# A change to a kernel

A Trainium2 kernel in raw Bass. Each change is traced through the code before it is run; then its result is given, and at the end why.

## The inputs

From the reference program:

~~~python
D_MODEL = 1024
BATCH = 1
SEQ = 1024
DEPTH = 1
DEC_BATCH = 1
DEC_SEQ = 512
PAST_LEN = 128
HEAD_DIM = 64
NA_HEADS = 8
WG_HEADS = 8
WG_KV_HEADS = 2
WG_GROUP = WG_HEADS // WG_KV_HEADS
NA_WIDTH = NA_HEADS * HEAD_DIM
WG_WIDTH = WG_HEADS * HEAD_DIM
WG_KV_WIDTH = WG_KV_HEADS * HEAD_DIM
MIX_WIDTH = NA_WIDTH + WG_WIDTH
IN_WIDTH = 3 * NA_WIDTH + WG_WIDTH + 2 * WG_KV_WIDTH
D_FF = -(-8 * D_MODEL // (3 * 256)) * 256
GRID_W = 64
NA_WIN_ROWS = 8
NA_WIN_COLS = 16
N_META = 16
WINDOW = 128
BLOCK = 128
T5_BUCKETS = 32
T5_MAX_DIST = 128
EPS = 1e-6
NEG_INF = -1e30
SPLITS = (NA_WIDTH, 2 * NA_WIDTH, 3 * NA_WIDTH, 3 * NA_WIDTH + WG_WIDTH,
          3 * NA_WIDTH + WG_WIDTH + WG_KV_WIDTH)
kernel_name = "hybrid_na_swa_encoder"
_drawn_inputs = setup_inputs
def setup_inputs(seed: int = 0) -> dict:
    key = jax.random.key(seed)
    ks = jax.random.split(key, 20)
    f32 = jnp.float32
    def nrm(k, shape, scale):
        return jax.random.normal(k, shape, f32) * scale
    def gain(k, shape):
        return 1.0 + 0.02 * jax.random.normal(k, shape, f32)
    return {
        "x_prompt": nrm(ks[0], (BATCH, SEQ, D_MODEL), 1.0),
        "x_sample": nrm(ks[1], (DEC_BATCH, DEC_SEQ, D_MODEL), 1.0),
        "meta_tokens": nrm(ks[2], (N_META, D_MODEL), 1.0),
        "t5_table": nrm(ks[3], (T5_BUCKETS, WG_HEADS), 0.1),
        "norm1_g": gain(ks[4], (DEPTH, D_MODEL)),
        "w_in": nrm(ks[5], (DEPTH, D_MODEL, IN_WIDTH), D_MODEL ** -0.5),
        "qn_a_g": gain(ks[6], (DEPTH, HEAD_DIM)),
        "kn_a_g": gain(ks[7], (DEPTH, HEAD_DIM)),
        "rpb_a": nrm(ks[8], (DEPTH, NA_HEADS, 2 * NA_WIN_ROWS - 1, 2 * NA_WIN_COLS - 1), 0.1),
        "qn_b_g": gain(ks[9], (DEPTH, HEAD_DIM)),
        "kn_b_g": gain(ks[10], (DEPTH, HEAD_DIM)),
        "sink_b": nrm(ks[11], (DEPTH, WG_HEADS), 0.5),
        "outn_a_g": gain(ks[12], (DEPTH, NA_WIDTH)),
        "outn_b_g": gain(ks[13], (DEPTH, WG_WIDTH)),
        "w_out": nrm(ks[14], (DEPTH, MIX_WIDTH, D_MODEL), MIX_WIDTH ** -0.5),
        "norm2_g": gain(ks[15], (DEPTH, D_MODEL)),
        "w_gate": nrm(ks[16], (DEPTH, D_MODEL, D_FF), D_MODEL ** -0.5),
        "w_up": nrm(ks[17], (DEPTH, D_MODEL, D_FF), D_MODEL ** -0.5),
        "w_down": nrm(ks[18], (DEPTH, D_FF, D_MODEL), D_FF ** -0.5),
    }
def setup_inputs(seed=0):
    import zlib
    import numpy as np
    out = dict(_drawn_inputs(seed))
    spreads = {}
    factors = {'qn_a_g': 4.822,
     'kn_a_g': 5.285,
     'qn_b_g': 4.968,
     'kn_b_g': 4.933,
     'sink_b': 8.0,
     'outn_a_g': 15.765,
     'outn_b_g': 15.586,
     'norm2_g': 5.117,
     't5_table': 3.443,
     'rpb_a': 3.094}
    for name, (base, spread) in spreads.items():
        noise = np.random.default_rng([zlib.crc32(name.encode()), seed]).standard_normal(out[name].shape)
        drawn = base * np.exp(spread * noise) if base else spread * noise
        out[name] = __import__('jax').numpy.asarray(drawn.astype(out[name].dtype))
    for name, factor in factors.items():
        out[name] = (out[name] * factor).astype(out[name].dtype)
    return out
~~~

## The kernel

This version passes the check below. Parts that the changes do not touch are left out, as marked.

~~~python
from contextlib import ExitStack
import numpy as np
import concourse.bass as bass
from concourse import mybir
F32 = mybir.dt.float32
F32R = mybir.dt.float32r
ALU = mybir.AluOpType
ACT = mybir.ActivationFunctionType
P = 128
D = 1024
KT = D // P
SEG = 512
NSEG = 3
NA = 8
HD = 64
META = 16
# ... lines 17 to 20 left out
EPS = 1e-6
WIN = 384
MK = META + 2
KEYS = MK + WIN
SLOTS = NA + 4
SEG_TILES = SEG // P
GEO = {"prompt": (16, 8), "sample": (8, 16)}
NT = {"prompt": 8, "sample": 4}
SEGS = {"prompt": (0, 1), "sample": (2,)}
PAD_A = 32
LEN_A = 800
LEN_BM = 144
LEN_B = 656
REL_M = 271
REL_B = 767
LEN_T5 = REL_M + REL_B
# ... lines 37 to 45 left out
def hybrid_encoder_layer(nc, x_prompt, x_sample, meta_tokens, t5_table, norm1_g, w_in, qn_a_g, kn_a_g,
# ... lines 47 to 57 left out
        return nc.alloc_sbuf_tensor_at(name, list(shape), dtype, offset=BASE + offset)
# ... lines 59 to 71 left out
    eps = r("eps", [P, 1])
# ... lines 73 to 91 left out
    t5_sb = s("t5_sb", [32, NA])
    bucket = s("bucket", [32, LEN_T5])
    band = s("band", [NA, LEN_T5])
    line_b = s("line_b", [NA, LEN_T5])
    xt, g1 = [], []
# ... lines 97 to 102 left out
    wraw = [s(f"wraw{i}", [P, KT, P]) for i in range(2)]
# ... lines 104 to 119 left out
    bias = [s(f"bias{i}", [P, 3, KEYS]) for i in range(2)]
# ... lines 121 to 132 left out
    woh, wol = s("woh", [P, KT, D], F32R), s("wol", [P, KT, D], F32R)
    woraw = [s(f"woraw{i}", [P, D]) for i in range(2)]
    msh = [s(f"msh{i}", [P, KT, P], F32R) for i in range(2)]
    msl = [s(f"msl{i}", [P, KT, P], F32R) for i in range(2)]
    junk2 = s("junk2", [P, D])
    osq = s("osq", [P, KT, P])
    osum = [s(f"osum{i}", [P, 2, P]) for i in range(2)]
    y_at = END - BASE - 12 * D * 4
    y_at -= y_at % 32
    assert s.offset <= y_at
    y = at("y", [P, 12, D], F32, y_at)
    s = Region(small)
    h2h, h2l = s("h2h", [P, KT, NSEG * SEG], F32R), s("h2l", [P, KT, NSEG * SEG], F32R)
    ffn_at = s.offset
    graw, uraw, draw = (s(n, [P, KT, P]) for n in ("graw", "uraw", "draw"))
    gh, gl, uh, ul, dh, dl = (s(n, [P, KT, P], F32R) for n in ("gh", "gl", "uh", "ul", "dh", "dl"))
    s2 = Region(s.offset)
    xn = [s2(f"xn{i}", [P, D]) for i in range(2)]
    g2 = s2("g2", [P, D])
    act_f = s("act_f", [P, NSEG * SEG])
    acth, actl = s("acth", [P, NSEG * SEG], F32R), s("actl", [P, NSEG * SEG], F32R)
    assert s.offset <= y_at
    line_a_dram = nc.dram_tensor("line_a_dram", [6, NA, LEN_A], F32, kind="Internal").ap()
    line_b_dram = nc.dram_tensor("line_b_dram", [3, NA, LEN_B], F32, kind="Internal").ap()
    table_a = nc.dram_tensor("table_a", [2, 3, NA, P, WIN], F32, kind="Internal").ap()
    table_b = nc.dram_tensor("table_b", [3, NA, P, KEYS], F32, kind="Internal").ap()
    with ExitStack() as ctx:
        bank = [ctx.enter_context(nc.psum_tensor(f"bank{i}", [P, 512], F32)) for i in range(8)]
        def sem(name):
            return ctx.enter_context(nc.semaphore(name))
        phase_done = sem("phase_done")
        passed = {e.engine: sem(f"passed_{n}") for e, n in
                  ((nc.vector, "vector"), (nc.gpsimd, "gpsimd"), (nc.tensor, "tensor"),
# ... lines 166 to 176 stand in the diff
        rms_done = sem("rms_done")
        rinv_done = sem("rinv_done")
        xn_done = sem("xn_done")
        turned = sem("turned")
        turned_hi = sem("turned_hi")
        turned_lo = sem("turned_lo")
        w_in_sem = [sem(f"w_in{i}") for i in range(2)]
        w_hi = sem("w_hi")
        w_lo = sem("w_lo")
# ... lines 186 to 264 left out
        def wait(eng, s, v):
            if not isinstance(v, int) or v > 0:
                eng.wait_ge(s, v)
        def waits_apart(eng, *waits):
            for s, v in waits:
                wait(eng, s, v)
            eng.sem_inc(passed[eng.engine], 1)
        def phase_end(eng, k):
            eng.drain().then_inc(phase_done, 1)
            eng.wait_ge(phase_done, 5 * k)
        def product(pe, out, lhs, rhs, start, stop):
            pe.matmul(out, lhs[0], rhs[0], start=start, stop=False, skip_group_check=True)
            pe.matmul(out, lhs[0], rhs[1], start=False, stop=False, skip_group_check=True)
            return pe.matmul(out, lhs[1], rhs[0], start=False, stop=stop, skip_group_check=True)
# ... lines 279 to 285 stand in the diff
        def norm_tiles(g):
            first = 0 if g == 0 else 5 + 4 * (g - 1)
            src = x_of["sample"] if g == 2 else x_of["prompt"]
            t0 = 0 if g == 2 else g * SEG
            tiles = [(first + i, P, i * P, src[t0 + i * P:t0 + (i + 1) * P, :]) for i in range(4)]
            if g == 0:
                tiles.append((first + 4, META, SEG, meta_tokens[:, :]))
            return tiles
        def pairs(eng, body):
            body(0, "q", 0)
            with eng.Fori(1, 4) as i:
                body(i, "q", i)
            with eng.Fori(0, 4) as i:
                body(i + 4, "kv", i)
            body(8, "kvb", 0)
        def columns(kind, slot, i):
            if kind == "q":
                return i * P + (0 if slot == 0 else 1536)
            if kind == "kv":
                return i * P + (512 if slot == 0 else 1024)
            return 2048 if slot == 0 else 2176
        def normed_number(g, kind, slot, i):
            return 13 * g + (2 * i + slot if kind == "q" else i + 8 if kind == "kv" else 12)
        def v_number(g, kind, i):
            return 5 * g + (i if kind == "kv" else 4)
        def units(g, kind, slot):
            u = [(0, SEG, bank[slot], bank[4 + slot])]
            if g == 0 and kind != "q":
                u.append((SEG, META, bank[2 + slot], bank[5]))
            return u
        def v_turns(g, kind):
            v = raw[1]
            if kind == "kvb" or g == 2:
                return [(v[:, t * P:(t + 1) * P], P, bank[6], t * P) for t in range(4)]
            return [(v[:, t * 64:(t + 1) * 64], 64, bank[6 + t // 4], (t % 4) * P) for t in range(8)]
        def v_dests(g, kind, i):
            c = 4 * P if kind == "kvb" else i * P
            out = []
            if kind == "kvb":
                t0 = 0 if g == 2 else 4 * g
                parts = [(bank[6], 0, P, t0)]
            elif g == 2:
                parts = [(bank[6], 0, P, 0)]
            else:
                parts = [(bank[6 + j], 64 * g, 64, 4 * j) for j in range(2)]
            for b, p0, rows, t0 in parts:
                src = b[0:rows, :].rearrange("p (t f) -> p t f", f=P)
                dst = [v[p0:p0 + rows, t0:t0 + 4, bass.ds(c, P)] for v in (vh, vl)]
# ... lines 334 to 353 left out
        class Att:
# ... lines 355 to 368 left out
            def q_parts(self, p, hh):
                rows = slice(64 * hh, 64 * hh + 64)
                out = []
                for j, g in enumerate(SEGS[self.seq]):
                    chunk = p + (0 if self.group == "A" else 4)
                    src = qm[rows, g, bass.ds(chunk, 1), :]
                    if self.group == "B":
                        src = src.rearrange("p o c -> p (o c)")
                        dst = [q[rows, j * SEG:(j + 1) * SEG] for q in self.qs[hh]]
                    else:
                        src = src.rearrange("p o (r t c) -> p (o t) r c", t=self.nt, c=self.cols)
                        dst = [q[rows, :].rearrange("p (t r c) -> p t r c", t=self.nt,
# ... lines 381 to 410 left out
            def o_parts(self, p, hh):
# ... lines 412 to 414 left out
                for half in range(self.nt // 4):
# ... lines 416 to 421 left out
                    for j, g in enumerate(SEGS[self.seq]):
                        dst = qm[rows, g, chunk, :].rearrange("p o (r t c) -> p (o t) r c", r=8, c=self.cols)
                        out.append((o[:, :, 8 * j:8 * j + 8, :], dst[:, 4 * half:4 * half + 4]))
                return out
            def v_of(self, p, hh):
                col = (p * 2 + hh) * HD if self.group == "A" else (p // 2) * HD + 512
                return [v[:, 0:self.nt, bass.ds(col, HD)] for v in (vh, vl)]
            def v_stage(self, hh):
                first = 4 * hh if self.seq == "sample" else 0
                return [v[:, first:first + self.nt, :] for v in (vsh, vsl)]
            def bias_load(self, p, hh):
                h = p * 2 + hh
                if self.group == "B":
                    return bias[hh][:, :, :], table_b[:, bass.ds(h, 1)].rearrange("k o p c -> (o p) k c")
                src = table_a[0 if self.seq == "prompt" else 1]
                return bias_rows[:, :, :], src[:, bass.ds(h, 1)].rearrange("k o p c -> (o p) k c")
        def bias_count(a, p, hh):
            return 16 * ((5 if hh == 0 else 4) * a + p + 1)
        def steps(eng, at_, step):
# ... lines 441 to 445 left out
            with eng.Fori(1, 4) as p:
# ... lines 447 to 457 left out
        def mix_tile(i, slot):
            flat = qm[:, :, :, :].rearrange("p g k c -> p g (k c)")
            seg = flat[:, bass.ds(i // 2, 1), :].rearrange("p o (k c) -> p (o k) c", k=KT)
            return seg[:, :, bass.ds((i % 2) * 2 * P + slot * P, P)]
        def wrapped(p):
            return p % 4
        UP_BANKS = [bank[5], bank[3], bank[4]]
        def down_bank(t, half):
            return [bank[3], bank[4], bank[6], bank[7]][2 * (t % 2) + half]
# ... lines 467 to 473 stand in the diff
                    for hh in range(2):
                        sp.dma_start(gains[64 * hh:64 * hh + 64, j:j + 1],
                                     g_.rearrange("a d -> d a")).then_inc(const_in, 16)
                sp.dma_start(sink[:, :], sink_b.broadcast_to((P, NA))).then_inc(const_in, 16)
                sp.dma_start(block[:, :], c_block).then_inc(const_in, 16)
# ... lines 479 to 487 stand in the diff
                    R, W = GEO[seq]
                    nt = NT[seq]
                    for k in range(3):
                        t = (0, 1, nt - 1)[k]
                        shift = (base_of_tile(t, nt) - t) * W
                        if seq == "sample":
                            c0, n = -15, 31
                        else:
                            c0, n = (-15, 24) if k == 2 else (-8, 24)
                        off = PAD_A + (R - 1 - 7) * 3 * W + c0 - shift
                        row = 8 * (3 * q + k)
                        dst = line_a[row:row + 8, off:off + 15 * 3 * W]
# ... lines 500 to 506 stand in the diff
                    m0 = P if k == 0 else 0
# ... lines 508 to 554 stand in the diff
                def room(p, hh):
                    if A.group == "A":
                        sp.wait_ge(bias_ready, 9 * (a // 2) + 2 * p + hh + 2)
                    else:
                        sp.wait_ge(maxed, A.tile(p, hh, A.nt - 1) + 1)
                load(0, 0)
                if A.group == "A":
                    room(0, -1)
                load(0, 1)
                with sp.Fori(0, 3) as p:
                    for hh in range(2):
                        room(p, hh)
                        load(p + 1, hh)
                room(3, 0)
# ... lines 569 to 585 stand in the diff
            for k in range(KT):
                wait(sp, wo_lo, k - 1)
                sp.dma_start(woraw[k % 2][:, :], w_out[0, k * P:(k + 1) * P, :]).then_inc(wo_in[k % 2], 16)
            sp.dma_start(y[:, 8:12, :], x_of["sample"].rearrange("(t p) d -> p t d", p=P)).then_inc(y_in, 16)
            phase_end(sp, END_OF["mix"])
            sp.dma_start(g2[:, :], norm2_g.broadcast_to((P, D))).then_inc(g2_in, 16)
            phase_end(sp, END_OF["mnorm"])
            gate_cols = w_gate[0].rearrange("(k p) c -> p k c", p=P)
            up_cols = w_up[0].rearrange("(k p) c -> p k c", p=P)
            def ffn_loads(f, first):
                for dst, src, s_in, s_free in ((graw, gate_cols[:, :, bass.ds(f * P, P)], gate_in, gate_lo),
                                               (uraw, up_cols[:, :, bass.ds(f * P, P)], up_in, up_lo)):
                    if not first:
                        sp.wait_ge(s_free, f)
                    sp.dma_start(dst[:, :, :], src).then_inc(s_in, 16)
                if not first:
                    sp.wait_ge(down_lo, f)
                sp.dma_start(draw[:, :, :].rearrange("p k c -> p (k c)"),
                             w_down[0, bass.ds(f * P, P), :]).then_inc(down_in, 16)
            ffn_loads(0, True)
            with sp.Fori(1, NF) as f:
                ffn_loads(f, False)
            for t in range(12):
                sp.wait_ge(y_add, 24 * (NF - 1) + 2 * t + 2)
                out = y_of["prompt"][t * P:(t + 1) * P, :] if t < 8 else y_of["sample"][(t - 8) * P:(t - 7) * P, :]
                sp.dma_start(out, y[:, t, :]).then_inc(stored, 16)
            sp.wait_ge(stored, 16 * 12)
# ... lines 613 to 619 stand in the diff
                        pool.wait_ge(w_hi, 18 * g + it * 2 + slot + 1)
                        pool.tensor_tensor(wl[slot][:, :, :], wraw[slot][:, :, :], f32(wh[slot][:, :, :]),
                                           ALU.subtract).then_inc(w_lo, 1)
                def body(it, kind, i):
# ... lines 624 to 629 stand in the diff
                A = Att(a)
                nt = A.nt
                if A.group == "A":
                    pool.wait_ge(att_const, 16 * (a // 2 + 1))
# ... lines 634 to 639 left out
                def masks(p, hh):
                    if A.group == "B":
                        return
                    pool.wait_ge(bias_in[hh], bias_count(a, p, hh))
                    for k in range(3):
                        b_, r_, m_ = (x.rearrange(order, k=3, c=A.cols) for x, order in (
                            (bias[hh][:, k, MK:KEYS], "p (k r c) -> p k r c"),
                            (bias_rows[:, k, :], "p (r k c) -> p k r c"),
                            (mask_a[:, k, :], "p (k r c) -> p k r c")))
                        op = pool.tensor_tensor(b_, r_, m_, ALU.add)
# ... lines 650 to 654 left out
                def step(p, hh, t, now, before):
# ... lines 656 to 673 left out
                    if now and t == nt - 1:
                        h = A.head(p, hh)
                        waits_apart(pool, (o_done, h))
                        col = (p * 2 + hh) * HD if A.group == "A" else (p // 2) * HD + 512
                        for src, dst in ((vmh, bdh), (vml, bdl)):
                            v = f32(src[:, bass.ds(col, HD)]).rearrange("p (o d) -> p o d", o=1)
                            own = block[:, 0:nt].rearrange("p (t o) -> p t o", o=1)
                            op = pool.tensor_tensor(
                                dst[:, 0:nt * HD].rearrange("p (t d) -> p t d", d=HD),
                                v.broadcast_to((P, nt, HD)), own.broadcast_to((P, nt, HD)), ALU.mult)
                        op.then_inc(vm_ready, 1)
                        if hh == 1:
                            pool.wait_ge(vm_ready, h + 1)
                            stage(p + 1, 1)
# ... lines 688 to 698 stand in the diff
            for k in range(1, KT, 2):
                pool.wait_ge(wo_lo, k)
                pool.wait_ge(wo_hi, k + 1)
                pool.tensor_tensor(wol[:, k, :], woraw[k % 2][:, :], f32(woh[:, k, :]), ALU.subtract
                                   ).then_inc(wo_lo, 1)
            with pool.Fori(0, 6) as i:
# ... lines 705 to 708 left out
            phase_end(pool, END_OF["mix"])
            phase_end(pool, END_OF["mnorm"])
# ... lines 711 to 713 left out
                    pool.wait_ge(s_hi, f + 1)
                    pool.tensor_tensor(lo[:, :, :], rw[:, :, :], f32(hi[:, :, :]), ALU.subtract).then_inc(s_lo, 1)
            with pool.Fori(0, NF) as f:
# ... lines 717 to 723 stand in the diff
                    for b in range(2):
                        act.wait_ge(turned, 2 * m + b + 1)
                        src = bank[2 * (m % 2) + b][:, 0:4 * rows].rearrange("p (k c) -> p k c", c=rows)
                        act.activation(hth[:, 4 * b:4 * b + 4, c0:c0 + rows], src, ACT.Copy
                                       ).then_inc(turned_hi, 1)
                for k, (m, rows, c0, _) in enumerate(tiles):
                    act.wait_ge(x_in[m % 3], 16 * (m // 3 + 1))
                    act.activation(junk1[0:rows, :], xt[g][m % 3][0:rows, :], ACT.Square,
                                   accum_out=ssq[0:rows, m:m + 1]).then_inc(ss_done, 1)
                    act.wait_ge(ss_done, m + 1)
                    act.activation(rms[0:rows, m:m + 1], ssq[0:rows, m:m + 1], ACT.Sqrt, bias=eps[0:rows, :],
                                   scale=1.0 / D).then_inc(rms_done, 1)
# ... lines 736 to 741 stand in the diff
                if free:
                    act.wait_ge(mm_done, 18 * g + it * 2 + slot - 1)
# ... lines 744 to 751 stand in the diff
                    for slot in range(2):
                        us = units(g, kind, slot)
                        if kind != "kvb":
                            weight_hi(g, it + 1, slot, True)
                        else:
                            act.wait_ge(mm_done, 18 * g + it * 2 + slot + 1)
                        wait(act, normed, j0 - 1 if kind == "q" and slot == 0 and not isinstance(i, int) else j0)
                        if slot in normed_slots:
                            for u0, w, b, _ in us:
# ... lines 761 to 763 left out
                        else:
                            act.wait_ge(v_turned, v_number(g, kind, i))
                            src, dst = us[0][2][:, 0:SEG], raw[1][:, 0:SEG]
                            if kind == "kv":
                                W = 16 if g == 2 else 8
                                src = src.rearrange("p (r t c) -> p t r c", r=8, c=W)
                                dst = dst.rearrange("p (t r c) -> p t r c", r=8, c=W)
                            op = act.activation(dst, src, ACT.Copy)
                            if g == 0:
                                src = us[1][2][:, 0:META].rearrange("p (o c) -> p o c", o=1)
                                op = act.activation(vtm[:, :].rearrange("p (o c) -> p o c", o=8),
                                                    src.broadcast_to((P, 8, META)), ACT.Copy)
                            op.then_inc(v_copied, 1)
                    for slot in normed_slots:
# ... lines 778 to 780 left out
                        for u0, w, _, mb in units(g, kind, slot):
                            op = act.activation(rt[slot][:, u0:u0 + w], mb[:, 0:w], ACT.Sqrt, bias=eps[:, :])
                        op.then_inc(root_done, 1)
                    if kind != "q":
                        act.wait_ge(v_turned, v_number(g, kind, i) + 1)
                        for src, hi, _ in v_dests(g, kind, i):
                            op = act.activation(hi, src, ACT.Copy)
                        if g == 0:
                            c = 4 * P if kind == "kvb" else i * P
                            op = act.activation(vmh[:, bass.ds(c, P)], bank[5][:, 0:P], ACT.Copy)
                        op.then_inc(v_hi, 1)
                        act.wait_ge(normed, j0 + 1)
                        for x, hi, _, _ in k_parts(g, kind, i):
# ... lines 794 to 797 left out
            def attention(a):
# ... lines 799 to 808 left out
                def step(p, hh, t, now, before):
                    if now:
# ... lines 811 to 813 left out
                        act.activation(x, x, ACT.Exp, bias=negm[:, hh, t:t + 1], scale=-1.0,
                                       accum_out=lsum[:, hh, t:t + 1]).then_inc(expd, 1)
                    b = back(A, p, hh, t, 2, now, before)
                    if b:
# ... lines 818 to 822 left out
                        ago = 1 if A.seq == "prompt" else 2
                        wait(act, pv_done, m - b[2] + last_block - ago * nt + 1)
                        act.activation(A.pt_out(b[1], b[2])[0],
                                       bank[2 + b[2] % 2][:, 0:WIN].rearrange("p (k c) -> p k c", c=P), ACT.Copy
                                       ).then_inc(p_hi, 1)
                    if t == 2 and before:
# ... lines 829 to 831 left out
                        act.activation(pmh[0:rows, :], bank[2][0:rows, WIN:WIN + P], ACT.Copy).then_inc(m_hi, 1)
                    if t == A.last and before:
                        hp = head_before(p, hh)
                        waits_apart(act, (o_done, A.head(*hp) + 1))
                        for src, dst in A.o_parts(*hp):
                            op = act.activation(dst, src, ACT.Copy)
                        op.then_inc(o_out, 1)
                    if now and t == 3:
                        h = A.tile(p, hh, 0)
                        waits_apart(act, (pv_done, h if A.seq == "prompt" else h - nt))
                        for dst, src in zip(A.v_stage(hh), A.v_of(p, hh)):
                            op = act.activation(dst, src, ACT.Copy)
                        op.then_inc(v_staged, 1)
                    if now and t == 2 and hh == 1:
                        stage(p + 1, 0)
                    if now and t == nt - 1 and hh == 1:
# ... lines 848 to 856 stand in the diff
            project(2)
            for a in (2, 3):
                attention(a)
# ... lines 860 to 865 left out
            def mix_hi(i, slot, first=False):
# ... lines 867 to 875 left out
                act.activation(group_rms[slot][:, :], bank[6][:, 0:2], ACT.Sqrt, bias=eps[:, :], scale=2.0 / D
                               ).then_inc(o_root, 1)
            def mix_ss(i, slot, first=False):
# ... lines 879 to 882 left out
                act.activation(junk2[:, :], y[:, bass.ds(tile_, 1), :].rearrange("p o c -> p (o c)"), ACT.Square,
                               accum_out=ssq[:, bass.ds(tile_, 1)]).then_inc(y_ss, 1)
# ... lines 885 to 889 left out
            with act.Fori(2, 6) as i:
# ... lines 891 to 896 left out
            act.activation(rms[:, 0:12], ssq[:, 0:12], ACT.Sqrt, bias=eps[:, :], scale=1.0 / D).then_inc(y_root, 1)
            phase_end(act, END_OF["mix"])
            with act.Fori(0, 6) as i:
                for slot in range(2):
                    for b in range(2):
                        act.wait_ge(turned2, i * 4 + slot * 2 + b + 1)
                        src = bank[2 * slot + b][:, :].rearrange("p (k c) -> p k c", c=P)
                        act.activation(h2h[:, 4 * b:4 * b + 4, bass.ds(i * 2 * P + slot * P, P)], src, ACT.Copy
                                       ).then_inc(turned2_hi, 1)
            phase_end(act, END_OF["mnorm"])
# ... lines 907 to 912 left out
            def ffn(f, first, last):
                split_hi(uraw, uh, up_in, up_mm, None if first else f * 3, f, up_hi)
                for u in range(3):
# ... lines 916 to 918 left out
                    act.activation(act_f[:, u * SEG:(u + 1) * SEG], bank[u][:, :], ACT.Silu
# ... lines 920 to 929 left out
            ffn(0, True, False)
            with act.Fori(1, NF - 1) as f:
                ffn(f, False, False)
# ... lines 933 to 951 stand in the diff
                def evac(m, rows, c0):
                    for b in range(2):
                        dve.wait_ge(turned_hi, 2 * m + b + 1)
                        src = bank[2 * (m % 2) + b][:, 0:4 * rows].rearrange("p (k c) -> p k c", c=rows)
                        sl = (slice(None), slice(4 * b, 4 * b + 4), slice(c0, c0 + rows))
                        dve.tensor_tensor(htl[sl], src, f32(hth[sl]), ALU.subtract).then_inc(turned_lo, 1)
                for k, (m, rows, c0, _) in enumerate(tiles):
                    dve.wait_ge(rms_done, m + 1)
                    dve.reciprocal(rms[0:rows, m:m + 1], rms[0:rows, m:m + 1]).then_inc(rinv_done, 1)
                    dve.wait_ge(rinv_done, m + 1)
                    x = xt[g][m % 3][0:rows, :]
                    dve.scalar_tensor_tensor(out=x, in0=x, scalar=rms[0:rows, m:m + 1], in1=g1[g][0:rows, :],
                                             op0=ALU.mult, op1=ALU.mult).then_inc(xn_done, 1)
# ... lines 965 to 970 stand in the diff
                def body(it, kind, i):
                    for slot in (0, 1) if kind == "q" else (0,):
                        j = normed_number(g, kind, slot, i)
                        us = units(g, kind, slot)
                        dve.wait_ge(root_done, j + 1)
                        for u0, w, _, _ in us:
                            op = dve.reciprocal(rt[slot][:, u0:u0 + w], rt[slot][:, u0:u0 + w])
                        op.then_inc(recip_done, 1)
                        dve.wait_ge(recip_done, j + 1)
                        for u0, w, _, _ in us:
                            if kind == "q":
                                out = qm[:, g, bass.ds(i + 4 * slot, 1), :].rearrange("p o c -> p (o c)")
                                gain = gains[:, 2 * slot:2 * slot + 1]
                            else:
                                out = rt[slot][:, u0:u0 + w]
                                gain = gains[:, 1:2] if kind == "kv" else gains[:, 3:4]
                            op = dve.scalar_tensor_tensor(out=out, in0=raw[slot][:, u0:u0 + w], scalar=gain,
                                                          in1=rt[slot][:, u0:u0 + w], op0=ALU.mult, op1=ALU.mult)
                        op.then_inc(normed, 1)
                    if kind != "q":
                        dve.wait_ge(v_hi, v_number(g, kind, i) + 1)
                        for src, hi, lo in v_dests(g, kind, i):
                            op = dve.tensor_tensor(lo, src, f32(hi), ALU.subtract)
                        if g == 0:
                            c = 4 * P if kind == "kvb" else i * P
                            op = dve.tensor_tensor(vml[:, bass.ds(c, P)], bank[5][:, 0:P],
                                                   f32(vmh[:, bass.ds(c, P)]), ALU.subtract)
                        op.then_inc(v_lo, 1)
                        dve.wait_ge(k_hi, v_number(g, kind, i) + 1)
                        for x, _, lo, native in k_parts(g, kind, i):
                            op = dve.tensor_tensor(lo, x, f32(native), ALU.subtract)
                        op.then_inc(k_lo, 1)
                pairs(dve, body)
                phase_end(dve, END_OF[f"proj{g}"])
            def attention(a):
                A = Att(a)
                nt = A.nt
                if A.group == "A":
# ... lines 1009 to 1017 left out
                def biases(p, hh):
                    if A.group == "B":
# ... lines 1020 to 1022 left out
                        dve.memset(bias[hh][:, :, META + 1:MK], MASKED).then_inc(bias_full, 1)
# ... lines 1024 to 1033 left out
                def step(p, hh, t, now, before):
# ... lines 1035 to 1040 left out
                    if now:
# ... lines 1042 to 1045 left out
                        dve.tensor_tensor_reduce(logit[:, t % 4, :], bank[t % 2][:, 0:KEYS],
                                                 bias[hh][:, kind_of_tile(t, nt), :], -1.0, 3e38,
                                                 ALU.add, ALU.min, negm[:, hh, t:t + 1]).then_inc(maxed, 1)
# ... lines 1049 to 1079 left out
            for k in range(0, KT, 2):
                wait(dve, wo_lo, k)
# ... lines 1082 to 1085 left out
            with dve.Fori(0, 6) as i:
                for slot in range(2):
                    dve.wait_ge(o_sq, i * 2 + slot + 1)
                    dve.tensor_reduce(osum[slot][:, :, :], osq[:, :, :].rearrange("p (g k) c -> p g c k", g=2),
                                      mybir.AxisListType.X, ALU.add).then_inc(o_sum, 1)
# ... lines 1091 to 1093 left out
                    for half in range(2):
# ... lines 1095 to 1097 left out
                        for group in range(2):
# ... lines 1099 to 1103 left out
                            op.then_inc(mix_add if group else mix_part, 1)
# ... lines 1105 to 1108 left out
            def evac2(i, slot):
                for b in range(2):
                    dve.wait_ge(turned2_hi, i * 4 + slot * 2 + b + 1)
                    src = bank[2 * slot + b][:, :].rearrange("p (k c) -> p k c", c=P)
                    c = bass.ds(i * 2 * P + slot * P, P)
                    dve.tensor_tensor(h2l[:, 4 * b:4 * b + 4, c], src, f32(h2h[:, 4 * b:4 * b + 4, c]),
                                      ALU.subtract).then_inc(turned2_lo, 1)
            def normed2(i, slot, first):
# ... lines 1117 to 1119 left out
                dve.scalar_tensor_tensor(out=xn[slot][:, :],
                                         in0=y[:, bass.ds(tile_, 1), :].rearrange("p o c -> p (o c)"),
                                         scalar=rms[:, bass.ds(tile_, 1)], in1=g2[:, :],
# ... lines 1123 to 1125 left out
            with dve.Fori(1, 6) as i:
# ... lines 1127 to 1131 left out
            phase_end(dve, END_OF["mnorm"])
            def add_down(f):
                for t in range(12):
                    for half in range(2):
                        dve.wait_ge(down_mm, f * 24 + 2 * t + half + 1)
                        yt = y[:, t, half * 512:half * 512 + 512]
                        dve.tensor_tensor(yt, down_bank(t, half)[:, :], yt, ALU.add).then_inc(y_add, 1)
# ... lines 1139 to 1151 left out
            with dve.Fori(1, NF) as f:
                ffn(f, False)
            add_down(NF - 1)
# ... lines 1155 to 1166 stand in the diff
                    for b in range(2):
                        wait(pe, turned_lo, 2 * (m - 2) + b + 1)
                        for k in range(4):
                            c = (4 * b + k) * P
# ... lines 1171 to 1176 stand in the diff
                def products(it, kind, i, slot):
                    pe.wait_ge(w_lo, 18 * g + it * 2 + slot + 1)
                    for u0, w, b, _ in units(g, kind, slot):
# ... lines 1180 to 1184 left out
                def after(kind, i, slot, first=False):
                    if kind == "q" or slot == 0:
# ... lines 1187 to 1193 left out
                        for u0, w, _, mb in units(g, kind, slot):
# ... lines 1195 to 1197 left out
                    else:
                        v = v_number(g, kind, i)
                        waits_apart(pe, (v_copied, v + 1), (v_lo, v))
                        for src, rows, b, c0 in v_turns(g, kind):
                            op = pe.transpose(b[0:rows, c0:c0 + P], src, ident[:, :])
                        if g == 0:
                            pe.wait_ge(root_done, normed_number(g, kind, 0, i) + 1)
                            op = pe.transpose(bank[5][:, 0:P], vtm[:, :], ident[:, :])
                        op.then_inc(v_turned, 1)
                def pair(it, kind, i, before, first=False):
                    products(it, kind, i, 0)
                    if before:
                        after(*before, 1)
                    products(it, kind, i, 1)
                    after(kind, i, 0, first)
                pair(0, "q", 0, None, True)
                with pe.Fori(1, 4) as i:
                    pair(i, "q", i, ("q", i - 1))
                pair(4, "kv", 0, ("q", 3))
                with pe.Fori(1, 4) as i:
                    pair(i + 4, "kv", i, ("kv", i - 1))
# ... lines 1219 to 1221 left out
            def attention(a):
# ... lines 1223 to 1225 left out
                def step(p, hh, t, now, before):
                    if now:
# ... lines 1228 to 1231 left out
                        wait(pe, maxed, n - 1)
# ... lines 1233 to 1240 left out
                    if b:
                        m = A.tile(*b)
                        pe.wait_ge(scaled, m + 1)
                        wait(pe, p_lo, m - 1)
# ... lines 1245 to 1258 left out
                    if b:
                        blocks = [x for x in range(nt) if A.tiles_of_block(x)[-1] == b[2]]
                        v = A.v_stage(b[1])
                        for x in blocks:
                            pe.wait_ge(p_lo, A.tile(*b) + 1)
                            if x == 0:
                                pe.wait_ge(v_staged, A.head(b[0], b[1]) + 1)
                                wait(pe, o_out, A.head(b[0], b[1]) - 1)
# ... lines 1267 to 1365 left out
def shape_constants():
# ... lines 1367 to 1371 left out
    for q, seq in enumerate(("prompt", "sample")):
        R, W = GEO[seq]
# ... lines 1374 to 1391 left out
    bucket = (np.arange(32)[:, None] == idx[None, :]).astype(np.float32)
    band = np.zeros((NA, LEN_T5), np.float32)
# ... lines 1394 to 1409 left out
        args.append(nc.dram_tensor(name, a.shape, mybir.dt.from_np(a.dtype), kind="ExternalInput").ap())
# ... lines 1411 to 1415 left out
~~~

## The check

Each version is built for the chip and then run in the instruction-level simulator with its race detector on. The run must end, and the outputs must be finite and agree with the reference within bounds. A version can fail by a data race, a semaphore race, a deadlock, NaN or inf, wrong values, a read of memory that it has not written, or a refusal by the build. The simulator fills memory that was never written with NaN and refuses most reads of bytes that still belong to an earlier tile.

## Change 1, to the kernel above

~~~diff
--- before.py
+++ after.py
@@ -166,11 +166,14 @@
                    (nc.scalar, "scalar"))}
         const_in = sem("const_in")
         line_in = sem("line_in")
+        t5_in = sem("t5_in")
+        eps_ready = sem("eps_ready")
         line_zero = sem("line_zero")
         line_mm = sem("line_mm")
         line_sum = sem("line_sum")
         line_out = sem("line_out")
-        table_out = sem("table_out")
+        table_a_out = [sem(f"table_a_out{q}") for q in range(2)]
+        table_b_out = sem("table_b_out")
         x_in = [sem(f"x_in{i}") for i in range(3)]
         g_in = sem("g_in")
         ss_done = sem("ss_done")
@@ -279,7 +282,7 @@
         def f32(ap):
             return ap.bitcast(F32)
         END_OF = {}
-        order = ["setup", "norm0", "proj0", "norm1", "proj1", "att0", "att1",
+        order = ["norm0", "proj0", "norm1", "proj1", "att0", "att1",
                  "norm2", "proj2", "att2", "att3", "mix", "mnorm"]
         for i, name in enumerate(order):
             END_OF[name] = i + 1
@@ -467,7 +470,34 @@
         blk = ctx.enter_context(nc.Block())
         @blk.sync
         def _(sp):
+            def norm_first(g):
+                for m, rows, _, src in norm_tiles(g)[:3]:
+                    sp.dma_start(xt[g][m % 3][0:rows, :], src).then_inc(x_in[m % 3], 16)
+                sp.dma_start(g1[g][:, :], norm1_g.broadcast_to((P, D))).then_inc(g_in, 16)
+            def norm_rest(g):
+                for m, rows, _, src in norm_tiles(g)[3:]:
+                    sp.wait_ge(turned, 2 * (m - 3) + 2)
+                    sp.dma_start(xt[g][m % 3][0:rows, :], src).then_inc(x_in[m % 3], 16)
+            w_in_cols = w_in[0].rearrange("(k p) c -> p k c", p=P)
+            def weight_load(kind, slot, i):
+                sp.dma_start(wraw[slot][:, :, :], w_in_cols[:, :, bass.ds(columns(kind, slot, i), P)]
+                             ).then_inc(w_in_sem[slot], 16)
+            def first_weights(g):
+                for slot in range(2):
+                    weight_load("q", slot, 0)
+            def weight_loads(g):
+                def load(it, kind, i):
+                    for slot in range(2):
+                        sp.wait_ge(w_lo, 18 * g + it * 2 + slot - 1)
+                        weight_load(kind, slot, i)
+                with sp.Fori(1, 4) as i:
+                    load(i, "q", i)
+                with sp.Fori(0, 4) as i:
+                    load(i + 4, "kv", i)
+                load(8, "kvb", 0)
             with nc.allow_non_contiguous_dma("bias rows of 31 and per-head gains"):
+                norm_first(0)
+                first_weights(0)
                 sp.dma_start(ident[:, :], c_ident).then_inc(const_in, 16)
                 sp.dma_start(head_mean[:, :], c_head_mean).then_inc(const_in, 16)
                 for j, g_ in enumerate((qn_a_g, kn_a_g, qn_b_g, kn_b_g)):
@@ -479,9 +509,11 @@
                 for j, g_ in enumerate((outn_a_g, outn_b_g)):
                     sp.dma_start(out_gain[:, 4 * j:4 * j + 4], g_.rearrange("a (k p) -> p (a k)", p=P)
                                  ).then_inc(const_in, 16)
-                sp.dma_start(t5_sb[:, :], t5_table).then_inc(line_in, 16)
-                sp.dma_start(bucket[:, :], c_bucket).then_inc(line_in, 16)
-                sp.dma_start(band[:, :], c_band).then_inc(line_in, 16)
+                sp.dma_start(t5_sb[:, :], t5_table).then_inc(t5_in, 16)
+                sp.dma_start(bucket[:, :], c_bucket).then_inc(t5_in, 16)
+                sp.dma_start(band[:, :], c_band).then_inc(t5_in, 16)
+                norm_rest(0)
+                phase_end(sp, END_OF["norm0"])
                 sp.wait_ge(line_zero, 1)
                 n_a = 0
                 for q, seq in enumerate(("prompt", "sample")):
@@ -500,7 +532,7 @@
                         dst = dst.rearrange("p (a b) -> p a b", b=3 * W)[:, :, 0:n]
                         sp.dma_start(dst, rpb_a[0, :, :, c0 + 15:c0 + 15 + n]).then_inc(line_in, 16)
                         n_a += 1
-                sp.wait_ge(line_in, 16 * (3 + n_a))
+                sp.wait_ge(line_in, 16 * n_a)
                 sp.dma_start(line_a_dram.rearrange("a h l -> (a h) l"), line_a[:, :]).then_inc(line_out, 16)
                 sp.wait_ge(line_sum, 1)
                 for k in range(3):
@@ -508,47 +540,18 @@
                     b0 = REL_M + (256, 128, 0)[k]
                     sp.dma_start(line_b_dram[k, :, 0:LEN_BM], line_b[:, m0:m0 + LEN_BM]).then_inc(line_out, 16)
                     sp.dma_start(line_b_dram[k, :, LEN_BM:LEN_BM + 511], line_b[:, b0:b0 + 511]).then_inc(line_out, 16)
+                weight_loads(0)
                 sp.wait_ge(line_out, 16 * 7)
-            phase_end(sp, END_OF["setup"])
-            def norm_loads(g):
-                sp.dma_start(g1[g][:, :], norm1_g.broadcast_to((P, D))).then_inc(g_in, 16)
-                for m, rows, _, src in norm_tiles(g):
-                    wait(sp, turned, 2 * (m - 3) + 2)
-                    sp.dma_start(xt[g][m % 3][0:rows, :], src).then_inc(x_in[m % 3], 16)
-                phase_end(sp, END_OF[f"norm{g}"])
-            def lay_out_a(q):
-                R, W = GEO["prompt" if q == 0 else "sample"]
-                for c in range(W):
-                    src = line_a_dram[3 * q, 0:1, PAD_A + (R - 1) * 3 * W - c:][0]
-                    src = bass.AP(src.tensor, src.offset, [[LEN_A, 3 * NA], [-3 * W, R], [1, WIN]])
-                    dst = table_a[q].rearrange("k h (r c) j -> (k h) r c j", c=W)[:, :, c, :]
-                    sp.dma_start(dst, src).then_inc(table_out, 16)
-            def lay_out_b():
-                for k0, n, off in ((0, MK, P - 1), (MK, WIN, LEN_BM + P - 1)):
-                    src = line_b_dram[0, 0:1, off:][0]
-                    src = bass.AP(src.tensor, src.offset, [[LEN_B, 3 * NA], [-1, P], [1, n]])
-                    dst = table_b[:, :, :, k0:k0 + n].rearrange("k h p c -> (k h) p c")
-                    sp.dma_start(dst, src).then_inc(table_out, 16)
-            def weight_loads(g):
-                src = w_in[0].rearrange("(k p) c -> p k c", p=P)
-                def load(it, kind, i, first):
-                    for slot in range(2):
-                        if not first:
-                            sp.wait_ge(w_lo, 18 * g + it * 2 + slot - 1)
-                        sp.dma_start(wraw[slot][:, :, :], src[:, :, bass.ds(columns(kind, slot, i), P)]
-                                     ).then_inc(w_in_sem[slot], 16)
-                load(0, "q", 0, g == 0)
-                with sp.Fori(1, 4) as i:
-                    load(i, "q", i, False)
-                with sp.Fori(0, 4) as i:
-                    load(i + 4, "kv", i, False)
-                load(8, "kvb", 0, False)
-                phase_end(sp, END_OF[f"proj{g}"])
+                norm_first(1)
+            phase_end(sp, END_OF["proj0"])
             def attention_loads(a):
                 A = Att(a)
                 if A.group == "A":
                     sp.dma_start(mask_a[:, :, :], c_mask_a[0 if A.seq == "prompt" else 1]).then_inc(att_const, 16)
-                sp.wait_ge(table_out, 16 * (8 + 2 if a < 2 else 8 + 2 + 16))
+                if A.group == "B":
+                    sp.wait_ge(table_b_out, 16 * 2)
+                else:
+                    sp.wait_ge(table_a_out[a // 2], 16 * A.cols)
                 def load(p, hh):
                     dst, src = A.bias_load(p, hh)
                     sp.dma_start(dst, src).then_inc(bias_in[hh], 16)
@@ -569,17 +572,19 @@
                 load(0, 0)
                 sp.wait_ge(bias_in[0], 16 * 5 * (a + 1))
                 phase_end(sp, END_OF[f"att{a}"])
-            norm_loads(0)
-            lay_out_a(0)
-            weight_loads(0)
-            norm_loads(1)
-            lay_out_b()
+            first_weights(1)
+            norm_rest(1)
+            phase_end(sp, END_OF["norm1"])
             weight_loads(1)
+            phase_end(sp, END_OF["proj1"])
             for a in (0, 1):
                 attention_loads(a)
-            norm_loads(2)
-            lay_out_a(1)
+            norm_first(2)
+            first_weights(2)
+            norm_rest(2)
+            phase_end(sp, END_OF["norm2"])
             weight_loads(2)
+            phase_end(sp, END_OF["proj2"])
             for a in (2, 3):
                 attention_loads(a)
             sp.dma_start(y[:, 0:8, :], x_of["prompt"].rearrange("(t p) d -> p t d", p=P)).then_inc(y_in, 16)
@@ -613,7 +618,6 @@
         @blk.gpsimd
         def _(pool):
             pool.memset(line_a[:, :], 0.0).then_inc(line_zero, 1)
-            phase_end(pool, END_OF["setup"])
             def project(g):
                 def weight_lo(it):
                     for slot in range(2):
@@ -624,6 +628,7 @@
                     if kind != "kvb":
                         weight_lo(it + 1)
                 weight_lo(0)
+                phase_end(pool, END_OF[f"norm{g}"])
                 pairs(pool, body)
                 phase_end(pool, END_OF[f"proj{g}"])
             def attention(a):
@@ -688,11 +693,9 @@
                 steps(pool, A, step)
                 phase_end(pool, END_OF[f"att{a}"])
             for g in (0, 1):
-                phase_end(pool, END_OF[f"norm{g}"])
                 project(g)
             for a in (0, 1):
                 attention(a)
-            phase_end(pool, END_OF["norm2"])
             project(2)
             for a in (2, 3):
                 attention(a)
@@ -717,7 +720,19 @@
                 ffn(f, False)
         @blk.scalar
         def _(act):
-            phase_end(act, END_OF["setup"])
+            def lay_out_a(q):
+                R, W = GEO["prompt" if q == 0 else "sample"]
+                for c in range(W):
+                    src = line_a_dram[3 * q, 0:1, PAD_A + (R - 1) * 3 * W - c:][0]
+                    src = bass.AP(src.tensor, src.offset, [[LEN_A, 3 * NA], [-3 * W, R], [1, WIN]])
+                    dst = table_a[q].rearrange("k h (r c) j -> (k h) r c j", c=W)[:, :, c, :]
+                    act.dma_start(dst, src).then_inc(table_a_out[q], 16)
+            def lay_out_b():
+                for k0, n, off in ((0, MK, P - 1), (MK, WIN, LEN_BM + P - 1)):
+                    src = line_b_dram[0, 0:1, off:][0]
+                    src = bass.AP(src.tensor, src.offset, [[LEN_B, 3 * NA], [-1, P], [1, n]])
+                    dst = table_b[:, :, :, k0:k0 + n].rearrange("k h p c -> (k h) p c")
+                    act.dma_start(dst, src).then_inc(table_b_out, 16)
             def norm(g):
                 tiles = norm_tiles(g)
                 def evac(m, rows, c0):
@@ -736,6 +751,8 @@
                     if k:
                         evac(*tiles[k - 1][:3])
                 evac(*tiles[-1][:3])
+                for slot in range(2):
+                    weight_hi(g, 0, slot, False)
                 phase_end(act, END_OF[f"norm{g}"])
             def weight_hi(g, it, slot, free):
                 act.wait_ge(w_in_sem[slot], 16 * (9 * g + it + 1))
@@ -744,8 +761,6 @@
                 act.activation(wh[slot][:, :, :], wraw[slot][:, :, :], ACT.Copy).then_inc(w_hi, 1)
             def project(g):
                 sq, rt = sq_of[g // 2], rt_of[g // 2]
-                for slot in range(2):
-                    weight_hi(g, 0, slot, g > 0)
                 def body(it, kind, i):
                     normed_slots = (0, 1) if kind == "q" else (0,)
                     j0 = normed_number(g, kind, 0, i)
@@ -848,9 +863,17 @@
                         stage(p + 1, 1)
                 steps(act, A, step)
                 phase_end(act, END_OF[f"att{a}"])
-            for g in (0, 1):
-                norm(g)
-                project(g)
+            act.wait_ge(eps_ready, 1)
+            norm(0)
+            project(0)
+            with nc.allow_non_contiguous_dma("runs of bias lines"):
+                act.wait_ge(line_out, 16 * 7)
+                lay_out_a(0)
+            norm(1)
+            project(1)
+            with nc.allow_non_contiguous_dma("runs of bias lines"):
+                lay_out_b()
+                lay_out_a(1)
             for a in (0, 1):
                 attention(a)
             norm(2)
@@ -933,19 +956,18 @@
             ffn(NF - 1, False, True)
         @blk.vector
         def _(dve):
-            dve.memset(eps[:, :], EPS)
+            dve.memset(eps[:, :], EPS).then_inc(eps_ready, 1)
             dve.wait_ge(const_in, 16 * 14)
             dve.memset(ones[:, :], 1.0)
             dve.memset(kmeta[:, :, META:MK].bitcast(F32), 0.0)
             for j in (0, 2):
                 dve.tensor_scalar(gains[:, j:j + 1], gains[:, j:j + 1], SCALE, None, ALU.mult)
-            dve.wait_ge(line_in, 16 * 9)
-            for k, c0 in enumerate(range(0, LEN_T5, 512)):
-                n = min(512, LEN_T5 - c0)
-                dve.wait_ge(line_mm, k + 1)
-                op = dve.tensor_tensor(line_b[:, c0:c0 + n], bank[k][0:NA, 0:n], band[:, c0:c0 + n], ALU.add)
-            op.then_inc(line_sum, 1)
-            phase_end(dve, END_OF["setup"])
+            def line_sums():
+                for k, c0 in enumerate(range(0, LEN_T5, 512)):
+                    n = min(512, LEN_T5 - c0)
+                    dve.wait_ge(line_mm, k + 1)
+                    op = dve.tensor_tensor(line_b[:, c0:c0 + n], bank[5 + k][0:NA, 0:n], band[:, c0:c0 + n], ALU.add)
+                op.then_inc(line_sum, 1)
             def norm(g):
                 tiles = norm_tiles(g)
                 dve.wait_ge(g_in, 16 * (g + 1))
@@ -965,6 +987,8 @@
                     if k:
                         evac(*tiles[k - 1][:3])
                 evac(*tiles[-1][:3])
+                if g == 0:
+                    line_sums()
                 phase_end(dve, END_OF[f"norm{g}"])
             def project(g):
                 sq, rt = sq_of[g // 2], rt_of[g // 2]
@@ -1155,12 +1179,12 @@
         @blk.tensor
         def _(pe):
             pe.wait_ge(const_in, 16 * 14)
-            pe.wait_ge(line_in, 16 * 9)
-            for k, c0 in enumerate(range(0, LEN_T5, 512)):
-                n = min(512, LEN_T5 - c0)
-                pe.matmul(bank[k][0:NA, 0:n], t5_sb[:, :], bucket[:, c0:c0 + n], start=True, stop=True
-                          ).then_inc(line_mm, 1)
-            phase_end(pe, END_OF["setup"])
+            def line_products():
+                pe.wait_ge(t5_in, 16 * 3)
+                for k, c0 in enumerate(range(0, LEN_T5, 512)):
+                    n = min(512, LEN_T5 - c0)
+                    pe.matmul(bank[5 + k][0:NA, 0:n], t5_sb[:, :], bucket[:, c0:c0 + n], start=True, stop=True
+                              ).then_inc(line_mm, 1)
             def norm(g):
                 for m, rows, _, _ in norm_tiles(g):
                     pe.wait_ge(xn_done, m + 1)
@@ -1171,6 +1195,8 @@
                             op = pe.transpose(bank[2 * (m % 2) + b][:, k * rows:(k + 1) * rows],
                                               xt[g][m % 3][0:rows, c:c + P], ident[0:rows, 0:rows])
                         op.then_inc(turned, 1)
+                if g == 0:
+                    line_products()
                 phase_end(pe, END_OF[f"norm{g}"])
             def project(g):
                 sq, rt = sq_of[g // 2], rt_of[g // 2]
~~~

### Trace

1. The diff, in order.
- Semaphores: `t5_in` and `eps_ready` are new; `table_out` splits into `table_a_out[0..1]` and `table_b_out`.
- `order` loses "setup".
- Sync: `norm_first`, `norm_rest`, `first_weights` and `weight_loads` move to the front; x tiles, g1 and the first weights load before the constants; the line DMAs run after the norm0 barrier; `norm_first(1)` runs inside proj0; `attention_loads` gets new table waits.
- Pool: the setup barrier goes, and `weight_lo(0)` precedes the norm barrier.
- Scalar: issues the table DMAs, waits `eps_ready`, and does `weight_hi(g, 0, ...)` in norm with `free` False.
- Vector and tensor: the T5 work moves to the end of norm(0), on banks 5 to 7.

2. Barriers. `eng.wait_ge(phase_done, 5 * k)` needs one increment per engine per phase, with norm0 now k = 1. Sync ends norm0 before the line work, then proj0, norm1, proj1, att0, att1, norm2, proj2, att2, att3, mix, mnorm. Pool ends norm{g} inside `project`, and its explicit calls were removed from both places. Scalar, vector and tensor end norm{g} in `norm` and proj{g} in `project`. Each engine meets every k once, in the same order.

3. Does dropping setup lose an ordering for constants? `const_in` receives ident, head_mean, 8 gains, sink, block and 2 output gains: 14 DMAs, 224. Tensor and vector both wait 16 * 14. Pool uses block and vector uses sink in attention, after norm0, which vector reaches only after that wait. Closed.

4. T5 lines. `t5_in` gets 3 × 16 = 48 and tensor waits 48. Vector reads band without its own wait, but `line_mm` comes from matmuls after the tensor wait on all three, so band has landed. LEN_T5 = 271 + 767 = 1038, giving c0 = 0, 512, 1024 with n = 512, 512, 14 and banks 5, 6, 7. Norm's transposes use `bank[2 * (m % 2) + b]`, banks 0 to 3. Vector reads bank 5 + k only after `line_mm` k + 1, and tensor is then in another bank. Proj0 uses banks 5 to 7 after the barrier. The PSUM page of the Trainium skill puts collisions at the same bank and quadrant, and none arises here.

5. Line counts. Six rpb DMAs give `line_in` 96; the wait is 16 * n_a = 96. `line_out` gets 1 + 3 × 2 = 7 DMAs, 112. Sync and scalar both wait 112. `line_sum` is raised in norm0, so sync cannot stall on it in proj0. Sync reaches `weight_loads(0)` with no dependence on proj0 except `w_lo`.

6. Could norm0 deadlock? Sync's `norm_rest(0)` waits turned 2 for m = 3 and 4 for m = 4. Tensor needs const_in, already issued, and xn_done, which needs x tiles 0 to 2 and g1, also issued. Scalar's `weight_hi` needs w_in_sem 16, also issued. Pool's `weight_lo(0)` needs w_hi 1 and 2, raised by scalar before its barrier. No cycle.

7. x slots. For g = 1, m = 5, 6, 7 take slots 2, 0, 1, and m = 8 takes slot 2. Before m = 5, x_in[2] has 16 from m = 2; scalar waits 16 * (5 // 3 + 1) = 32. For m = 6 the wait is 48: x_in[0] had 32 from m = 0 and 3, plus 16. m = 8 waits turned 2 * 5 + 2 = 12: norm0 gives 10 and m = 5 gives two more. The first three waits were dropped, but the norm0 barrier precedes `norm_first(1)`, so tile readers of norm0 are done. Norm2 loads follow the att1 barrier. g_in reaches 16, 32, 48 as vector expects.

8. Weights. For g = 1, `first_weights(1)` stands after the proj0 barrier, so wraw readers are done. Scalar waits 16 * (9 + 0 + 1) = 160 on each slot, which is the tenth load. The old `free` wait on mm_done at it = 0 is replaced by the proj{g-1} barrier, which tensor drains into; for g = 2 att1 also lies between. In the loop at g = 0, it = 1 waits w_lo 1 and 2; the last, it = 8, waits 15 and 16. Each load follows the pool read of the old bytes, and so also scalar's, through w_hi. One semaphore per slot has one DMA in flight, as the DMA page of the Trainium skill advises.

9. Tables. Scalar issues 8 DMAs for q = 0 (W = 8), 2 for b and 16 for q = 1. Sync waits `16 * A.cols`. A.cols is set in left-out lines, but `"p (k r c) -> p k r c"` with `c=A.cols` and `raw` layouts of W = 8 and 16 fit W. The old a < 2 constant of 8 + 2 agrees with 8 and 2. Attention 0 waits 128 on its own table; groups B wait 32. The sources are DRAM lines finished by `line_out` 112. A DMA issued from the scalar queue is HWDGE on the DMA page, a plain copy with no cast, so it is legal.

10. SBUF overlap. Do t5_sb, bucket, band, line_a and line_b share bytes with xt[0], wraw, hth, wh or proj0 buffers? Formerly the setup barrier separated them; now x and weights load while line_a is memset, and lines are read into proj0. Printed, `t5_sb ... line_b` and `wraw` both come from an allocator `s`, but lines 97 to 102 between them and the region starts are left out. Likewise xt[1] and g1[1] are filled during proj0. A suggestive fit: three x tiles plus g1 are 16 KiB per partition, one segment of qm at 8 × 512 × 4 bytes, and the lists are indexed by g; with that placement xt[1] stays clear until q of proj1. `sp.wait_ge(line_out, 16 * 7)` just before `norm_first(1)` also orders line reads before those writes. The deciding lines are not printed, so no overlap is established.

11. Forecast. Barriers, counts, banks and table waits all agree. The riskiest new access is `norm_first(1)` within proj0, closed against earlier tile readers by `phase_end(sp, END_OF["norm0"])` and against line reads by the `line_out` wait. The remaining risk is a data race through an unseen region overlap. A pass is the forecast.

Verdict before the run: it passes the check (chance of passing: 69 in 100).

### Result

The version passed the check.

## Why change 1 passed

A near version failed with a semaphore race:

~~~text
SemaphoreRace: SP (I-337) waits for semaphore $113 table_out >= 128, which can be met by Activation (I-2054) (incremented it to 16), Activation (I-2055) (incremented it to 32), Activation (I-2056) (incremented it to 48), Activation (I-2057) (incremented it to 64), Activation (I-2058) (incremented it to 80), Activation (I-2059) (incremented it to 96), Activation (I-2060) (incremented it to 112), Activation (I-2061) (incremented it to 128) and also by Activation (I-2055) (incremented it to 32), Activation (I-2056) (incremented it to 48), Activation (I-2057) (incremented it to 64), Activation (I-2058) (incremented it to 80), Activation (I-2059) (incremented it to 96), Activation (I-2060) (incre [cut]
~~~

From that version to this one:

~~~diff
--- before.py
+++ after.py
@@ -173,5 +173,6 @@
         line_sum = sem("line_sum")
         line_out = sem("line_out")
-        table_out = sem("table_out")
+        table_a_out = [sem(f"table_a_out{q}") for q in range(2)]
+        table_b_out = sem("table_b_out")
         x_in = [sem(f"x_in{i}") for i in range(3)]
         g_in = sem("g_in")
@@ -548,5 +549,8 @@
                 if A.group == "A":
                     sp.dma_start(mask_a[:, :, :], c_mask_a[0 if A.seq == "prompt" else 1]).then_inc(att_const, 16)
-                sp.wait_ge(table_out, 16 * (8, 8 + 2 + 16, 8 + 2 + 16, 8 + 2 + 16)[a])
+                if A.group == "B":
+                    sp.wait_ge(table_b_out, 16 * 2)
+                else:
+                    sp.wait_ge(table_a_out[a // 2], 16 * A.cols)
                 def load(p, hh):
                     dst, src = A.bias_load(p, hh)
@@ -723,5 +727,5 @@
                     src = bass.AP(src.tensor, src.offset, [[LEN_A, 3 * NA], [-3 * W, R], [1, WIN]])
                     dst = table_a[q].rearrange("k h (r c) j -> (k h) r c j", c=W)[:, :, c, :]
-                    act.dma_start(dst, src).then_inc(table_out, 16)
+                    act.dma_start(dst, src).then_inc(table_a_out[q], 16)
             def lay_out_b():
                 for k0, n, off in ((0, MK, P - 1), (MK, WIN, LEN_BM + P - 1)):
@@ -729,5 +733,5 @@
                     src = bass.AP(src.tensor, src.offset, [[LEN_B, 3 * NA], [-1, P], [1, n]])
                     dst = table_b[:, :, :, k0:k0 + n].rearrange("k h p c -> (k h) p c")
-                    act.dma_start(dst, src).then_inc(table_out, 16)
+                    act.dma_start(dst, src).then_inc(table_b_out, 16)
             def norm(g):
                 tiles = norm_tiles(g)
~~~

The place most easily broken is the first attention wait for its bias table. Scalar issues `lay_out_a(0)` before norm1, then `lay_out_b()` and `lay_out_a(1)` after `project(1)`. No printed line makes it wait for the 8 earlier DMAs or for sync's wait.

In the near version all 8 + 2 + 16 = 26 DMAs incremented `table_out`, while attention 0 waited for 16 * 8 = 128. The message shows that wait met by I-2054 to I-2061, and also by a set beginning at I-2055. Its end is cut, but only the table DMAs increment `table_out`, so a set without I-2054 needs a later one, from `lay_out_b()` or `lay_out_a(1)`. The wait could therefore pass with part of `table_a[0]` unwritten.

Here each wait equals everything its semaphore ever receives: `table_a_out[0]` 8 × 16 = 128, `table_b_out` 32, and `table_a_out[1]` 256, taking `A.cols` as 8 and 16. No other DMA can fill the count.

The message reports the two ways to meet the wait, and the DMA page gives the reason: DMAs with no wait between them finish in no fixed order, so a shared semaphore can reach a partial count early.

The kernel before the change was protected differently. Sync waited for 8 + 2, all it had issued by then, and issued `lay_out_a(1)` only after attention 1. The pass says nothing about a chip; that was not run.

The trace in hindsight. The forecast was right. Step 9 decided it: it found 128 "on its own table", 32 for B, and 16 DMAs for q = 1. It compared totals but never asked why one semaphore would fail once scalar issues later tables without waiting, so the central risk was closed only in part. Step 11 instead ranked `norm_first(1)` as riskiest. Step 9 rested on left-out lines for `A.cols`. Step 10 rested on left-out region starts and a guessed placement; the pass settles that the checker found no race there, though not where the regions lie, and that `A.cols` gives counts it accepts.

To carry over. When DMAs move to another queue and are issued ahead of a wait, check that the wait's value equals all increments that can have reached its semaphore by then, apart from those ordered after the increments it counts. A partial count on a semaphore shared with later DMAs that are not ordered after the first ones does not show that the first ones landed.
